# A change to a kernel

A Trainium2 kernel in raw Bass. Each change is traced through the code before it is run; then its result is given, and at the end why.

## The inputs

From the reference program:

~~~python
D_MODEL = 2048
BATCH = 1
SEQ = 256
DEPTH = 1
DEC_BATCH = 8
DEC_SEQ = 4
PAST_LEN = 2048
PAGE_SIZE = 128
N_BRANCH = 3
BRANCH_W = 3 * D_MODEL // 8
DK_A = 128
DV_A = 128
H_A = BRANCH_W // DV_A
CONV_W = 4
CHUNK_A = 64
DK_B = 64
DV_B = 128
H_B = BRANCH_W // DV_B
GLA_RANK = 16
GLA_NORMALIZER = 16.0
CHUNK_B = 16
N_C = 64
H_C = BRANCH_W // N_C
DECAY_LORA = 64
AAA_LORA = 64
GATE_LORA = 128
GN_EPS = 64e-5
D_FF = 5504
NORM_EPS = 1e-6
QKV_A = 2 * H_A * DK_A + H_A * DV_A
A_COLS = (QKV_A, H_A * DV_A, H_A, H_A)
B_COLS = (H_B * DK_B, H_B * DK_B, H_B * DV_B, H_B * DV_B, GLA_RANK)
C_COLS = (BRANCH_W, BRANCH_W, BRANCH_W, DECAY_LORA, AAA_LORA, GATE_LORA)
N_A = sum(A_COLS)
N_B = sum(B_COLS)
N_CC = sum(C_COLS)
N_GATE = N_BRANCH * D_MODEL
IN_COLS = (N_A, N_B, N_CC, N_GATE)
N_IN = sum(IN_COLS)
kernel_name = 'hybrid_gdn_gla_rwkv7_macaron_step'
~~~

The reference program's inputs, by name, type and shape:

~~~text
x_prompt: float32 [1, 256, 2048]
x_sample: float32 [8, 4, 2048]
state_gdn: float32 [1, 8, 6, 128, 128]
state_gdn_conv: float32 [1, 8, 3, 2304]
state_gla: float32 [1, 8, 6, 64, 128]
state_rwkv: float32 [1, 8, 12, 64, 64]
state_rwkv_shift: float32 [1, 8, 1, 2560]
w_in: float32 [1, 2048, 14108]
conv_a: float32 [1, 4, 2304]
a_log: float32 [1, 6]
dt_bias: float32 [1, 6]
gdn_norm: float32 [1, 128]
gla_gk_up: float32 [1, 16, 384]
gla_gk_bias: float32 [1, 384]
gla_norm: float32 [1, 128]
rwkv_mu: float32 [1, 2560]
rwkv_w0: float32 [1, 768]
rwkv_w_up: float32 [1, 64, 768]
rwkv_a0: float32 [1, 768]
rwkv_a_up: float32 [1, 64, 768]
rwkv_g_up: float32 [1, 128, 768]
rwkv_k_k: float32 [1, 768]
rwkv_k_a: float32 [1, 768]
rwkv_r_k: float32 [1, 768]
rwkv_ln_w: float32 [1, 768]
rwkv_ln_b: float32 [1, 768]
w_branch: float32 [1, 3, 768, 2048]
w_out: float32 [1, 2048, 2048]
norm_ff1: float32 [1, 2048]
w_ff1_up: float32 [1, 2048, 11008]
w_ff1_down: float32 [1, 5504, 2048]
norm_mix: float32 [1, 2048]
norm_ff2: float32 [1, 2048]
w_ff2_up: float32 [1, 2048, 11008]
w_ff2_down: float32 [1, 5504, 2048]
norm_final: float32 [2048]
~~~

## The kernel

This version passes the check below. Parts that the changes do not touch are left out, as marked.

~~~python
import math
from contextlib import ExitStack
import concourse.bass as bass
from concourse import mybir
F32 = mybir.dt.float32
F32R = mybir.dt.float32r
ALU = mybir.AluOpType
ACT = mybir.ActivationFunctionType
ADD, SUB, MUL = ALU.add, ALU.subtract, ALU.mult
P = 128
D = 2048
KD = D // P
TP, NSEQ, TS = 256, 8, 4
NT = TP + NSEQ * TS
FF = 5504
FT = FF // P
HALVES = (22, 21)
BW = 768
BT = BW // P
RANK, DLORA = 16, 64
N_A, N_B, N_C = 3084, 2320, 2560
COL_BA, COL_B, COL_LOW, COL_C = 3072, N_A, N_A + 2304, N_A + N_B
COL_GATE = N_A + N_B + N_C
EPS = 1e-6
GN_EPS = 64e-5
CP, CS = 32, TS
BLOCKS = ((0, 128, CP), (128, 128, CP), (256, 32, CS))
GAP = 3
SEQW = TP + GAP
PW = SEQW + NSEQ * (TS + GAP)
CW = (TP // CP) * (CP + 1) + NSEQ * (CS + 1)
RING = 4
SLOT = 1024
AHEAD = 2
R_FF1, R_MIX, R_FF2, R_FIN, R_MU, R_W0, R_A0, R_KK, R_KA, R_RK, R_LNW, R_LNB, R_GDN, R_GLA = (
    0, 16, 32, 48, 64, 84, 90, 96, 102, 108, 114, 120, 126, 127)
R_BIAS = 72
def plan():
    ph = []
    def add(name, per_body, times, groups):
        ph.append(dict(name=name, n=per_body, times=times, groups=groups))
    def ff(f):
        for h, tiles in enumerate(HALVES):
            add(f"up{f}{h}", 8, tiles // 2, 2)
            if tiles % 2:
                add(f"up{f}{h}t", 4, 1, 1)
            add(f"down{f}{h}", tiles, 2, 4)
# ... lines 48 to 57 left out
    use, group = [0] * RING, 2
# ... lines 59 to 62 left out
        use = [u + p["times"] * c for u, c in zip(use, p["per"])]
        group += p["times"] * p["groups"]
    return {p["name"]: p for p in ph}
PLAN = plan()
ORDER = list(PLAN)
WOVEN = ("inA", "inB", "inBt", "gate")
WOVEN_SLOTS = [(name, it, s) for name in WOVEN for it in range(PLAN[name]["times"])
               for s in range(PLAN[name]["n"])]
GROUPS_A = PLAN["inB"]["group0"] - PLAN["inA"]["group0"]
GROUPS_B = PLAN["gate"]["group0"] - PLAN["inB"]["group0"]
GROUPS_G = PLAN["branch"]["group0"] - PLAN["gate"]["group0"]
def build(nc, i, o):
    ctx = ExitStack()
    with ctx:
        base = (nc.sbuf_base + 63) // 64 * 64
        class Map:
            def __init__(self, at, end):
                self.at, self.end = (at + 31) // 32 * 32, end
            def __call__(self, name, shape, dt=F32):
                t = nc.alloc_sbuf_tensor_at(name, shape, dt, offset=self.at)
                n = 4
                for s in shape[1:]:
                    n *= s
                self.at += (n + 31) // 32 * 32
                assert self.at <= self.end, (name, self.at, self.end)
                return t
        fixed = Map(base, nc.sbuf_usable_end)
        x = fixed("x", [P, KD, NT])
        xh = fixed("xh", [P, KD, NT], F32R)
# ... lines 92 to 98 left out
        par1 = fixed("par1", [P, P])
        par2 = fixed("par2", [P, 75])
        low = fixed("low", [P, 2, NT])
# ... lines 102 to 116 left out
        hidh = hid("hidh", [P, HALVES[0], NT], F32R)
        hidl = hid("hidl", [P, HALVES[0], NT], F32R)
# ... lines 119 to 123 left out
        YB, YA, YC = 0, BT, 2 * BT
        BRANCHES, Y_OF = (0, 2, 1), (YA, YC, YB)
# ... lines 126 to 131 left out
        work = tmp("work", [P, 2, NT])
        prodt = tmp("prodt", [P, 2, NT])
        sq = tmp("sq", [P, 2, NT])
        rstd = tmp("rstd", [P, NT])
        normed = tmp("normed", [P, 2, NT])
# ... lines 137 to 139 left out
        projA = nc.dram_tensor("projA", (P, 24, PW), F32, kind="Internal").ap()
        projB = nc.dram_tensor("projB", (P, 18, NT), F32, kind="Internal").ap()
        gatesD = nc.dram_tensor("gatesD", (P, 3, KD * NT), F32, kind="Internal").ap()
        ps = ctx.enter_context(nc.psum_tensor("ps", [P, 8, 512], F32))
        sems = {}
        def sem(name):
            if name not in sems:
                sems[name] = ctx.enter_context(nc.semaphore(name))
            return sems[name]
# ... lines 149 to 151 left out
        multiplied = [sem(f"multiplied{q}") for q in range(RING)]
        acc_empty = sem("acc_empty")
        gate_ready = sem("gate_ready")
# ... lines 155 to 162 left out
        def source(name, s, it):
# ... lines 164 to 182 left out
            return w_branch[:, n, 3 * r:3 * r + 3, bass.ds((2 * it + pair) * 256, 256)], 3
        def use(p, s, it):
            q = s % RING
            return it * p["per"][q] + (p["base"][q] + s // RING)
        def ahead(p, s, it):
            s += AHEAD
            if s < p["n"]:
                return s % RING, use(p, s, it)
            s -= p["n"]
            return s, it * p["per"][s] + (p["base"][s] + p["per"][s])
        def turns(eng, p, body, unrolled=False):
            if p["times"] == 1 or unrolled:
                for it in range(p["times"]):
                    body(it)
            else:
                with eng.Fori(0, p["times"]) as it:
                    body(it)
        LAST = ORDER[-1]
        NORMED = ("up00", "low", "up10")
        WOVEN_REST = 4 * len(WOVEN_SLOTS)
        woven = {}
        def woven_units(engine, units):
            at = woven.get(engine, 0)
            woven[engine] = min(at + units, WOVEN_REST)
            return [divmod(u, 4) for u in range(at, woven[engine])]
        def sp_program(sp):
# ... lines 209 to 211 left out
            for name in ORDER:
                p = PLAN[name]
                def body(it):
                    for s in range(p["n"]):
                        q = s % RING
                        src, kk = source(name, s, it)
                        if kk > 1 and len(src.shape) == 4:
                            dst = raw[:, q, :].rearrange("p (k c n) -> p k c n", k=kk, c=2)
                            parts = [(dst[:, :, c, :], src[:, :, c, :]) for c in range(2)]
                        elif kk == 1:
                            f, h = int(name[4]), int(name[5])
                            parts = [(raw[:, q, c:c + 512],
                                      w_down[f][:, h * HALVES[0] + s, bass.ds(it * 1024 + c, 512)])
                                     for c in (0, 512)]
                        else:
                            dst = raw[:, q, 0:kk * 256].rearrange("p (k n) -> p k n", k=kk)
                            parts = [(dst[:, a:b, :], src[:, a:b, :]) for a, b in ((kk // 2, kk), (0, kk // 2))]
                        sp.wait_ge(lo_ready[q], use(p, s, it) + 1)
                        for dst, src in parts:
                            sp.dma_start(dst, src).then_inc(landed[q], 16)
                        if name == "branch" and s % 6 == 3:
                            pair = s // 6
                            sp.wait_ge(sem("B_whole"), 1)
                            sp.wait_ge(sem("kept_stored"), 16 * (GROUPS_A + GROUPS_B + GROUPS_G))
                            sp.wait_ge(acc_empty, it * 6 + (p["group0"] + 3 * pair - 3))
                            sp.dma_start(gates[:, pair, :, :],
                                         gatesD[:, :, bass.ds(it * (4 * NT) + 2 * pair * NT, 2 * NT)]).then_inc(sem("gates_landed"), 16)
# ... lines 239 to 246 left out
        def pe_program(pe):
            def three(out, q, col, rh, rl, start, stop):
                w, wl = hi[:, q, col:col + P], lo[:, q, col:col + P]
                pe.matmul(out, w, rh, start=start, stop=False)
                pe.matmul(out, w, rl, start=False, stop=False)
                return pe.matmul(out, wl, rh, start=False, stop=stop)
            def phase(name):
# ... lines 254 to 256 left out
                def body(it):
                    for s in range(p["n"]):
                        q = s % RING
                        pe.wait_ge(lo_ready[q], use(p, s, it) + 2)
                        if down:
                            for m in range(8):
                                g = it * 4 + (p["group0"] + m // 2)
                                if s == 0 and m % 2 == 0:
                                    pe.wait_ge(acc_empty, g - 3)
                                mm = three(ps[:, m, 0:NT], q, m * P, hidh[:, s, :], hidl[:, s, :],
                                           s == 0, s == p["n"] - 1)
                            mm.then_inc(multiplied[q], 1)
                            continue
                        size = 2 if br else 4
                        g, r = s // size, s % size
                        G = it * p["groups"] + (p["group0"] + g)
                        if r == 0:
                            pe.wait_ge(acc_empty, G - 1)
                        if s < 4 and name in NORMED:
                            pe.wait_ge(sem("xn_ready"), KD * NORMED.index(name) + 4 * (s + 1))
                        if name == "out" and s < 4:
                            pe.wait_ge(sem("merged_ready"), 2 * s + 2)
                        if br:
                            y0 = Y_OF[g % 3] + 3 * r
                            if s < 6:
                                pe.wait_ge(sem("y_ready"), 3 * (s + 1))
                            for k in range(3):
                                for c in range(2):
                                    mm = three(ps[:, g % 2 * 2 + c, 0:NT], q, (2 * k + c) * P,
                                               yh[:, y0 + k, :], yl[:, y0 + k, :],
                                               r == 0 and k == 0, r == 1 and k == 2)
                        else:
                            for k in range(4):
                                for c in range(2):
                                    mm = three(ps[:, g % 2 * 2 + c, 0:NT], q,
                                               (2 * k + c) * P, xh[:, 4 * r + k, :], xl[:, 4 * r + k, :],
                                               r == 0 and k == 0, r == 3 and k == 3)
                        mm.then_inc(multiplied[q], 1)
                turns(pe, p, body)
            def weave(units):
                for j, k in woven_units("pe", units):
                    name, it, s = WOVEN_SLOTS[j]
                    p, q, r = PLAN[name], s % RING, s % 4
                    if k == 0 and r == 0:
                        pe.wait_ge(acc_empty, p["group0"] + it * p["groups"] + s // 4)
                    if k == 0:
                        pe.wait_ge(lo_ready[q], use(p, s, it) + 2)
                    for c in range(2):
                        mm = three(ps[:, 6 + c, 0:NT], q, (2 * k + c) * P, xh[:, 4 * r + k, :],
                                   xl[:, 4 * r + k, :], r == 0 and k == 0, r == 3 and k == 3)
                    if k == 3:
                        mm.then_inc(multiplied[q], 1)
            pe_setup(pe)
            for name in ORDER:
                if name in NORMED:
                    pe_norm(pe, NORMED.index(name))
                if name in WOVEN:
                    continue
                if name.startswith("down"):
# ... lines 316 to 323 left out
            for kq in range(4):
                for b, (t0, n, _) in enumerate(BLOCKS):
                    r = 3 * kq + b
                    pe.wait_ge(sem("final_ready"), 4 * (kq + 1))
                    if r >= 4:
                        pe.wait_ge(sem("rows_out"), r - 3)
# ... lines 330 to 333 left out
        def hidden_before(name):
            f, h = int(name[4]), int(name[5])
            return f * FT + (HALVES[0] if h == 0 else FT)
        def pe_setup(pe):
            for q in range(RING):
                pe.nop().then_inc(multiplied[q], 1)
            pe.wait_ge(sem("consts"), 1)
            pe.wait_ge(sem("prow_landed"), PROWS * 16)
            pe.transpose(ps[:, 0, 0:P], prow[:, 0, :], ident[:, :])
            pe.transpose(ps[:, 1, 0:75], prow[0:75, 1, :], ident[0:75, 0:75]).then_inc(sem("par_turned"), 1)
            pe.wait_ge(sem("x_landed"), 48)
            for b, (t0, n, _) in enumerate(BLOCKS):
                for kq in range(4):
                    r = 4 * b + kq
                    if r >= 4:
                        pe.wait_ge(sem("x_copied"), r - 3)
                    for k in range(4):
                        mm = pe.transpose(ps[:, 2 + r % 4, k * P:k * P + n],
                                          xrow[0:n, b, (4 * kq + k) * P:(4 * kq + k + 1) * P],
                                          ident[0:n, 0:n])
                    mm.then_inc(sem("x_turned"), 1)
        def pe_norm(pe, n):
            for k in range(KD):
                pe.wait_ge(sem("sq_ready"), n * KD + k + 1)
                pe.matmul(ps[:, 7, 0:NT], ones[:, :], sq[:, k % 2, :], start=k == 0,
                          stop=k == KD - 1).then_inc(sem("sq_used"), 1)
        def act_program(act):
            def split(place):
                q, u = place
                act.wait_ge(landed[q], (u + 1) * 32)
                act.wait_ge(multiplied[q], u + 1)
                act.activation(hi[:, q, :], raw[:, q, :], ACT.Copy).then_inc(hi_ready[q], 1)
            def phase(name):
                p = PLAN[name]
                size = {"up": 4, "do": p["n"], "br": 2}.get(name[0:2], 4)
                def body(it):
                    for s in range(p["n"]):
                        q = s % RING
                        if not (name == LAST and it == 1 and s + AHEAD >= p["n"]):
                            split(ahead(p, s, it))
                        if (s + 1) % size:
                            continue
                        g = s // size
                        G = it * p["groups"] + (p["group0"] + g)
                        if name.startswith("up"):
                            act.wait_ge(multiplied[q], use(p, s, it) + 2)
                            act.activation(work[:, 0, :], ps[:, g % 2 * 2, 0:NT],
                                           ACT.Silu).then_inc(gate_ready, 1)
                            act.wait_ge(acc_empty, G + 1)
                            m = HALVES[int(name[3])] - 1 if name.endswith("t") else it * 2 + g
                            act.activation(hidh[:, bass.ds(m, 1), :], prodt[:, 0:1, :],
                                           ACT.Copy).then_inc(hid_hi, 1)
                        if name == "branch" and g % 3 == 0:
                            act.wait_ge(sem("gates_landed"), it * 32 + 16 * (g // 3 + 1))
                            gg = gates[:, g // 3, :, :]
                            act.activation(gg, gg, ACT.Sigmoid).then_inc(gate_ready, 1)
                        if name == "branch" and g % 3 == 2:
                            act.wait_ge(sem("gated"), it * 4 + 2 * (g // 3 + 1))
                            pair = bass.ds((it * 2 + g // 3) * 2, 2)
                            act.activation(xh[:, pair, :], merged[:, pair, :], ACT.Copy).then_inc(sem("merged_hi"), 1)
                turns(act, p, body, name == LAST)
            def weave(units):
                for j, k in woven_units("act", units):
                    name, it, s = WOVEN_SLOTS[j]
                    p, q = PLAN[name], s % RING
                    if k == 0:
                        split(ahead(p, s, it))
                    if k < 3 or s % 4 < 3:
                        continue
                    g = it * p["groups"] + s // 4
                    G = p["group0"] + g
                    n = G - PLAN["inA"]["group0"]
                    act.wait_ge(multiplied[q], use(p, s, it) + 2)
                    if n:
                        act.wait_ge(sem("kept_stored"), 16 * n)
                    else:
                        act.wait_ge(sem("consts"), 2)
                    if name == "inA":
                        act.activation(kept[:, :, GAP:SEQW], ps[:, 6:8, 0:TP], ACT.Copy)
                        act.activation(kept[:, :, SEQW:PW].rearrange("p c (b t) -> p c b t", t=GAP + TS)[:, :, :, GAP:],
                                       ps[:, 6:8, TP:NT].rearrange("p c (b t) -> p c b t", t=TS),
                                       ACT.Copy).then_inc(acc_empty, 1)
                        dst, src = projA[:, 2 * g:2 * g + 2, :], kept[:, :, :]
                    else:
                        act.activation(kept[:, :, 0:NT], ps[:, 6:8, 0:NT], ACT.Copy).then_inc(acc_empty, 1)
                        m = n - GROUPS_A
                        dst = (projB[:, 2 * m:2 * m + 2, :] if name != "gate" else
                               gatesD[:, g // 8, g % 8 * 2 * NT:(g % 8 * 2 + 2) * NT].rearrange("p (c t) -> p c t", c=2))
                        src = kept[:, :, 0:NT]
                    act.wait_ge(acc_empty, G + 1)
                    act.dma_start(dst, src).then_inc(sem("kept_stored"), 16)
            act_setup(act)
# ... lines 426 to 441 left out
        def act_split(act, src, dst, n, done):
            for k in range(n):
                act.activation(dst[:, k, :], src[:, k, :], ACT.Copy).then_inc(done, 1)
        def act_setup(act):
            pass
        def act_norm(act, n):
            groups = (2, PLAN["low"]["group0"], PLAN["up10"]["group0"],
                      PLAN[LAST]["group0"] + 8)[n]
            act.wait_ge(acc_empty, groups)
            if n == 0:
                act.wait_ge(sem("x_copied"), 12)
            for k in range(KD):
                if n or k > 1:
                    act.wait_ge(sem("sq_used"), n * KD + k - 1)
                act.activation(sq[:, k % 2, :], x[:, k, :], ACT.Square).then_inc(sem("sq_ready"), 1)
            act.wait_ge(sem("ms_ready"), n + 1)
            act.activation(rstd[:, :], rstd[:, :], ACT.Sqrt).then_inc(sem("root_ready"), 1)
            if n == 3:
                return
            for k in range(KD):
                act.wait_ge(sem("normed_ready"), n * KD + k + 1)
                act.activation(xh[:, k, :], normed[:, k % 2, :], ACT.Copy).then_inc(sem("xn_hi"), 1)
        def dve_program(dve):
            def split(place):
                q, u = place
                dve.wait_ge(hi_ready[q], u + 1)
                dve.tensor_tensor(lo[:, q, :], raw[:, q, :], hi[:, q, :].bitcast(F32),
                                  SUB).then_inc(lo_ready[q], 1)
            def phase(name):
                p = PLAN[name]
                size = {"up": 4, "do": p["n"], "br": 2}.get(name[0:2], 4)
                def body(it):
                    for s in range(p["n"]):
# ... lines 475 to 480 left out
                        G = it * p["groups"] + (p["group0"] + g)
                        if name.startswith("up"):
                            f, h = int(name[2]), int(name[3])
                            m = HALVES[h] - 1 if name.endswith("t") else it * 2 + g
                            F = f * FT + h * HALVES[0] + m
                            dve.wait_ge(multiplied[q], use(p, s, it) + 2)
                            dve.wait_ge(gate_ready, F + (KD // 2 * f + 1))
                            dve.tensor_tensor(prodt[:, 0, :], work[:, 0, :], ps[:, g % 2 * 2 + 1, 0:NT],
                                              MUL).then_inc(acc_empty, 1)
                            dve.wait_ge(hid_hi, F + 1)
                            dve.tensor_tensor(hidl[:, bass.ds(m, 1), :], prodt[:, 0:1, :],
                                              hidh[:, bass.ds(m, 1), :].bitcast(F32),
                                              SUB).then_inc(hid_lo, 1)
                        elif name.startswith("down"):
                            dve.wait_ge(multiplied[q], use(p, s, it) + 2)
                            for j in range(4):
                                xx = x[:, bass.ds(it * 8 + 2 * j, 2), :]
                                dve.scalar_tensor_tensor(xx, ps[:, 2 * j:2 * j + 2, 0:NT], 0.5, xx,
                                                         MUL, ADD).then_inc(acc_empty, 1)
                        elif name == "out":
                            dve.wait_ge(multiplied[q], use(p, s, it) + 2)
                            xx = x[:, bass.ds((it * 2 + g) * 2, 2), :]
                            dve.tensor_tensor(xx, ps[:, g % 2 * 2:g % 2 * 2 + 2, 0:NT], xx,
                                              ADD).then_inc(acc_empty, 1)
                        elif name == "low":
                            dve.wait_ge(multiplied[q], use(p, s, it) + 2)
                            dve.tensor_copy(low[:, :, :], ps[:, 0:2, 0:NT]).then_inc(acc_empty, 1)
                        elif name.startswith("in"):
                            m = (it * 2 + g) * 2
                            dve.wait_ge(multiplied[q], use(p, s, it) + 2)
                            b = g % 2 * 2
                            dve.tensor_copy(proj[:, bass.ds(m, 2), GAP:SEQW], ps[:, b:b + 2, 0:TP])
                            for c in range(2):
                                cp = dve.tensor_copy(
                                    proj[:, bass.ds(m + c, 1), SEQW:PW].rearrange(
                                        "p o (b t) -> p (o b) t", t=GAP + TS)[:, :, GAP:],
                                    ps[:, b + c, TP:NT].rearrange("p (b t) -> p b t", t=TS))
                            cp.then_inc(acc_empty, 1)
                        elif name == "branch":
                            n, m = g % 3, (it * 2 + g // 3) * 2
# ... lines 521 to 541 left out
            def weave(units):
                for j, k in woven_units("dve", units):
                    name, it, s = WOVEN_SLOTS[j]
                    if k == 3:
                        split(ahead(PLAN[name], s, it))
# ... lines 547 to 569 left out
        def dve_setup(dve):
            for q in range(RING):
                dve.nop().then_inc(lo_ready[q], 1)
            dve.wait_ge(sem("par_turned"), 1)
            dve.tensor_copy(par1[:, :], ps[:, 0, 0:P]).then_inc(acc_empty, 1)
            dve.tensor_copy(par2[:, :], ps[:, 1, 0:75]).then_inc(acc_empty, 1)
            for b, (t0, n, _) in enumerate(BLOCKS):
                for kq in range(4):
                    r = 4 * b + kq
                    dve.wait_ge(sem("x_turned"), r + 1)
                    dve.tensor_copy(x[:, 4 * kq:4 * kq + 4, t0:t0 + n],
                                    ps[:, 2 + r % 4, :].rearrange("p (k t) -> p k t", k=4)[:, :, 0:n]
                                    ).then_inc(sem("x_copied"), 1)
        def dve_norm(dve, n):
            dve.wait_ge(sem("sq_used"), KD * (n + 1))
            dve.tensor_scalar(rstd[:, :], ps[:, 7, 0:NT], 1.0 / D, EPS, MUL, ADD).then_inc(sem("ms_ready"), 1)
            dve.wait_ge(sem("root_ready"), n + 1)
            dve.reciprocal(rstd[:, :], rstd[:, :]).then_inc(sem("rstd_ready"), 1)
            dve.wait_ge(sem("rstd_ready"), n + 1)
            gain = (R_FF1, R_MIX, R_FF2, R_FIN)[n]
            for k in range(KD):
                if n == 3:
                    dve.scalar_tensor_tensor(x[:, k, :], x[:, k, :], par1[:, gain + k:gain + k + 1],
                                             rstd[:, :], MUL, MUL).then_inc(sem("final_ready"), 1)
                    continue
                if k > 1:
                    dve.wait_ge(sem("xn_ready"), n * KD + k - 1)
                dve.scalar_tensor_tensor(normed[:, k % 2, :], x[:, k, :], par1[:, gain + k:gain + k + 1],
                                         rstd[:, :], MUL, MUL).then_inc(sem("normed_ready"), 1)
                if k:
                    xn_low(dve, n, k - 1)
            if n < 3:
                xn_low(dve, n, KD - 1)
        def xn_low(dve, n, k):
            dve.wait_ge(sem("xn_hi"), n * KD + k + 1)
            dve.tensor_tensor(xl[:, k, :], normed[:, k % 2, :], xh[:, k, :].bitcast(F32),
                              SUB).then_inc(sem("xn_ready"), 1)
        class Steps:
            def __init__(self, eng, name):
                self.eng, self.name, self.n, self.done, self.needed = eng, name, 0, {}, {}
            def link(self, ins):
                self.n += 1
                ins.then_inc(sem(self.name), 1)
                self.eng.wait_ge(sem(self.name), self.n)
            def mark(self, ins, step):
                self.done[step] = self.done.get(step, 0) + 1
                ins.then_inc(sem(step), 1)
                if self.name != "pe_chain":
                    self.eng.wait_ge(sem(step), self.done[step])
            def need(self, step, by=1):
                self.needed[step] = self.needed.get(step, 0) + by
                self.eng.wait_ge(sem(step), self.needed[step])
        steps = {}
        def on(eng, name):
            if name not in steps:
                steps[name] = Steps(eng, name)
            return steps[name]
        y_c = y_at + YC * NT * 4
        y_a = y_at + YA * NT * 4
        proj = Map(arena0, y_c)("proj", [P, 24, PW])
        NEG = -math.exp(-0.5)
        def kind(b):
            t0, n, c = BLOCKS[b]
            return mk[b // 2], n, c, n // c, t0, (0, 4 * (CP + 1), 8 * (CP + 1))[b]
# ... lines 634 to 638 left out
        def recur_tiles(m, n, tag, ft, last):
            t = {}
            for k in ("m16", "off", "mt", "m2", "m2t", "tt"):
                t[k] = m(f"{k}{tag}", [P, 6, n])
            for k in last:
                t[k] = m(f"{k}{tag}", [P, 6, n])
            return t
        def maps_C(n, tag):
# ... lines 647 to 665 left out
            if n == P:
                t["s"] = m("sC", [P, 2, 3, P])
                t["so"] = f("soC", [P, 3, 64])
            else:
                t["sd"] = m("sdC", [P, NSEQ, P])
                t["s0"] = m("s0C", [P, NSEQ, P])
                t["um"] = m("umC", [32, NSEQ, P])
# ... lines 673 to 690 left out
        psf = ps[:, :, :].rearrange("p a b -> p (a b)")
        def region(r, n, m, rows=None):
            rows = slice(0, n) if rows is None else rows
            return psf[rows, r * 1024:(r + 1) * 1024].rearrange("p (h t) -> p h t", t=P)[:, 0:6, 0:m]
        def cell(r, q, n, m):
            return ps[0:n, 2 * r + q // 4, q % 4 * P:q % 4 * P + m]
        def parity(r, par, n, m):
            return ps[0:n, 2 * r + par, :].rearrange("p (h t) -> p h t", t=P)[:, 0:3, 0:m]
        def bc(ap, axis, size):
            ap = ap.unsqueeze(axis)
            shape = list(ap.shape)
            shape[axis] = size
            return ap.to_broadcast(shape)
        SOLVE = {P: (2, 3, 3, 3, 2, 2, 2), 32: (1, 1, 1)}
        def pe_solve(pe, t, n, weave):
            e = on(pe, "pe_chain")
            units = iter(SOLVE[n])
            I = ident[0:n, 0:n]
# ... lines 709 to 713 left out
            def square(a, at, second=True):
                for q in range(6):
                    mm = pe.matmul(cell(0, q, n, n), t[at][0:n, q, :], t[a][0:n, q, :], start=True, stop=True)
                if second:
                    for q in range(6):
                        mm = pe.matmul(cell(1, q, n, n), t[a][0:n, q, :], t[at][0:n, q, :], start=True, stop=True)
                return mm
            def extend(a):
                for q in range(6):
                    mm = pe.matmul(cell(2, q, n, n), t[a][0:n, q, :], t["tt"][0:n, q, :], start=True, stop=True)
                return mm
# ... lines 725 to 754 left out
        def dve_solve(dve, t, n, weave):
            e = on(dve, "dve_chain")
            units = iter(SOLVE[n])
            T = lambda k: t[k][0:n, :, :]
# ... lines 759 to 791 left out
        U = dict(start=8, feat=6, hist=16, shift=80, lora=4, kk=6, prod=8, tok=2, wz=2, z=1, scz=0, sco=2, s0t=1, ssz=1, sso=3,
# ... lines 793 to 816 left out
            def load_sd(p):
                for par in range(2):
                    pool.dma_start(ts["sd"][64 * par:64 * par + 64, :, 64 * par:64 * par + 64],
                                   i["state_rwkv"][0, :, 2 * p + par].rearrange("b v k -> v b k")).then_inc(sem("C_sd"), 16)
# ... lines 821 to 988 left out
        def chunks(ap, c):
            return ap.rearrange("p h (j t) -> p h j t", t=c)
        def cums(cs, p0, b, tiles=3):
            _, n, c, nch, _, c0 = kind(b)
            v = cs[:, p0:p0 + tiles, c0:c0 + nch * (c + 1)].rearrange("p h (j t) -> p h j t", t=c + 1)
            rep = lambda k: v[:, :, :, k:k + 1].to_broadcast([P, tiles, nch, c])
            return v[:, :, :, 1:], v[:, :, :, 0:c], rep(c // 2), rep(c), v[:, :, :, c]
# ... lines 996 to 1054 left out
        def act_norm_tail(e, act, tag, sq_):
            e.need("fin_eps")
            e.link(act.activation(sq_[:, :, :], sq_[:, :, :], ACT.Ln))
            e.mark(act.activation(sq_[:, :, :], sq_[:, :, :], ACT.Exp, scale=-0.5), "fin_rs")
        def dve_mixC(dve, weave):
# ... lines 1060 to 1069 left out
            for k in range(20):
# ... lines 1071 to 1073 left out
                W = PW - GAP
# ... lines 1075 to 1107 left out
            for b in range(3):
# ... lines 1109 to 1113 left out
                for g in range(2):
                    p0 = 3 * g
                    inc, exc, mid, end, _ = cums(csC, p0, b)
                    C = lambda k: chunks(t[k][:, :, :], c)
                    A = lambda k: t[k][:, :, :]
# ... lines 1119 to 1160 left out
                    if n == P:
                        for j in range(nch):
                            u = slice(CP * j, CP * j + CP)
                            e.need("sc_z")
                            e.mark(dve.tensor_tensor(t["z"][u, :, :], ps[u, 0, 0:3 * P].rearrange("p (h t) -> p h t", t=P),
                                                     t["zb"][u, :, :], ADD), "sc_z_kept")
                            weave(U["scz"])
                            e.need("sc_os")
                            for par in range(2):
                                h = slice(64 * par, 64 * par + 64)
                                s = t["s"][h, g, :, h]
                                e.link(dve.tensor_tensor(s, s, t["pl"][h, :, j:j + 1].to_broadcast([64, 3, 64]), MUL))
                                ins = dve.tensor_tensor(s, ps[h, 4, 0:3 * P].rearrange("p (h t) -> p h t", t=P)[:, :, h], s, ADD)
                                if par:
                                    e.mark(ins, "sc_s_kept")
                                else:
# ... lines 1177 to 1224 left out
            Y = ybuf[:, YC:YC + 6, :]
# ... lines 1226 to 1256 left out
        def maps_A(n, tag):
# ... lines 1258 to 1271 left out
            t["pl"] = m("pl" + tag, [P, 6, 8])
            if n == P:
                t["s"] = m("sA", [P, 6, P])
            else:
                for k in range(2):
                    t["s0", k] = m(f"s0A{k}", [P, NSEQ, P])
                t["um"] = m("umA", [32, NSEQ, P])
# ... lines 1279 to 1308 left out
            def load(h):
                pool.dma_start(t["s0", h % 2][:, :, :], src(h)).then_inc(sem(f"{tag}_s0_{h % 2}"), 16)
# ... lines 1311 to 1411 left out
        def pe_head_norm(e, pe, tag, sq_):
            e.need("hn_sq")
            for h in range(6):
                mm = pe.matmul(ps[:, h, 0:NT], ones[:, :], sq_[:, h, :], start=True, stop=True)
            e.mark(mm, "hn_sum")
# ... lines 1417 to 1468 left out
        def dve_mixA(dve, weave):
# ... lines 1470 to 1484 left out
            W = PW - GAP
# ... lines 1486 to 1514 left out
            for b in range(3):
# ... lines 1516 to 1520 left out
                R = lambda k: t[k][0:n, :]
                T = lambda k: t[k][0:n, :, 0:n]
# ... lines 1523 to 1565 left out
                if n == P:
                    for j in range(nch):
                        u = slice(CP * j, CP * j + CP)
                        e.need("sc_z")
                        e.mark(dve.tensor_tensor(t["z"][u, :, :], region(0, n, P, u), t["zb"][u, :, :], ADD), "sc_z_kept")
                        weave(U["ascz"])
                        e.need("sc_os")
                        s = t["s"][:, :, :]
                        e.link(dve.tensor_tensor(s, s, t["pl"][:, :, j:j + 1].to_broadcast([P, 6, P]), MUL))
                        e.mark(dve.tensor_tensor(s, region(1, P, P), s, ADD), "sc_s_kept")
                        weave(U["asco"])
                else:
                    for h in range(6):
# ... lines 1579 to 1586 left out
                        e.link(dve.tensor_tensor(s0, s0, bc(t["pl"][:, h, :], 2, P), MUL))
# ... lines 1588 to 1597 left out
        def dve_head_norm(e, dve, tag, sq_, gate, y0, gain, meanwhile=None):
            Y = ybuf[:, y0:y0 + 6, :]
            e.mark(dve.tensor_tensor(sq_[:, :, :], Y, Y, MUL), "hn_sq")
            e.need("hn_sum")
            e.mark(dve.tensor_scalar(sq_[:, :, :], ps[:, 0:6, 0:NT], 1.0 / P, EPS, MUL, ADD), "fin_eps")
            if meanwhile:
                meanwhile(0, 2 * BT)
            e.need("fin_rs")
            e.link(dve.scalar_tensor_tensor(Y, Y, par1[:, gain:gain + 1], sq_[:, :, :], MUL, MUL))
            e.link(dve.tensor_tensor(Y, Y, gate, MUL))
# ... lines 1608 to 1616 left out
        def maps_B(n, tag):
# ... lines 1618 to 1623 left out
            t["pl"] = m("pl" + tag, [P, 3, 8])
            if n == P:
                t["s"] = m("sB", [P, 3, P])
            else:
                for k in range(2):
                    t["s0", k] = m(f"s0B{k}", [P, NSEQ, P])
                t["vm"] = m("vmB", [32, 2, NSEQ, P])
# ... lines 1631 to 1752 left out
        Y_ORDER = [y + k for y in Y_OF for k in range(BT)]
        def split_y(act, tiles):
            for k in tiles:
                act.activation(yh[:, k, :], ybuf[:, k, :], ACT.Copy).then_inc(sem("y_hi"), 1)
        def dve_mixB(dve, weave):
# ... lines 1758 to 1773 left out
            for b in range(3):
# ... lines 1775 to 1782 left out
                C = lambda k: chunks(t[k][:, :, :], c)
                A = lambda k: t[k][:, :, :]
# ... lines 1785 to 1800 left out
                e.need("B_tok_kept")
                if n == P:
                    for j in range(nch):
                        e.need("sc_os")
                        s = t["s"][:, :, :]
                        e.link(dve.tensor_tensor(s, s, t["pl"][:, :, j:j + 1].to_broadcast([P, 3, P]), MUL))
                        e.mark(dve.tensor_tensor(s, ps[:, 3, 0:3 * P].rearrange("p (h t) -> p h t", t=P), s, ADD), "sc_s_kept")
                        weave(U["bsco"])
                else:
                    for p in range(3):
# ... lines 1811 to 1819 left out
                        e.link(dve.tensor_tensor(s0, s0, bc(t["pl"][:, p, :], 2, P), MUL))
# ... lines 1821 to 1832 left out
            def rest(k0, k1):
                for k in range(k0, k1):
                    y = Y_ORDER[k]
                    dve.wait_ge(sem("y_hi"), k + 1)
                    dve.tensor_tensor(yl[:, y, :], ybuf[:, y, :], yh[:, y, :].bitcast(F32), SUB).then_inc(sem("y_ready"), 1)
# ... lines 1838 to 1847 left out
        PROWS = len(vectors) + 2
        def pool_program(pool):
            made = [0]
            def chain(ins):
                made[0] += 1
                ins.then_inc(sem("pool_chain"), 1)
                pool.wait_ge(sem("pool_chain"), made[0])
            def keep(t, conds, fill=0.0):
                for cond, b0, pattern, mult in conds:
                    chain(pool.affine_select(out=t, in_=t, compare_op=cond, fill=fill, base=b0,
                                             pattern=pattern, channel_multiplier=mult))
            GE = ALU.is_ge
# ... lines 1860 to 1896 left out
        def _(sp):
            sp_program(sp)
        @block.gpsimd
        def _(pool):
            pool_program(pool)
        @block.scalar
        def _(act):
            act_program(act)
        @block.vector
        def _(dve):
            dve_program(dve)
        @block.tensor
        def _(pe):
            pe_program(pe)
INS = ["x_prompt", "x_sample", "state_gdn", "state_gdn_conv", "state_gla", "state_rwkv", "state_rwkv_shift",
# ... lines 1912 to 1915 left out
OUTS = [("y_prompt", (1, TP, D)), ("y_sample", (NSEQ, TS, D)),
# ... lines 1917 to 1921 left out
def kernel(**inputs):
# ... lines 1923 to 1926 left out
    arrays, ins, outs = {}, {}, {}
    for name in INS:
        a = np.ascontiguousarray(inputs[name])
        arrays[f"in_{name}"] = a
        ins[name] = nc.dram_tensor(f"in_{name}", a.shape, mybir.dt.from_np(a.dtype), kind="ExternalInput").ap()
    for name, shape in OUTS:
        outs[name] = nc.dram_tensor(f"out_{name}", shape, F32, kind="ExternalOutput").ap()
# ... lines 1934 to 1937 left out
~~~

## The check

Each version is built for the chip and then run in the instruction-level simulator with its race detector on. The run must end, and the outputs must be finite and agree with the reference within bounds. A version can fail by a data race, a semaphore race, a deadlock, NaN or inf, wrong values, a read of memory that it has not written, or a refusal by the build. The simulator fills memory that was never written with NaN and refuses most reads of bytes that still belong to an earlier tile. The race detector takes semaphore waits and drains, with what follows from them, as order. Queue order serves between TensorE's matmuls and transposes, except in the row-tile case below; on another engine it does not order a compute instruction's write after an earlier compute instruction's read, whatever the distance. It also counts as data races, when nothing orders them, two engines on one PSUM bank and 32-partition quadrant, reads included; two matmuls from different row tiles of one tiling mode into one bank and quadrant; and two Pool instructions in which different Q7 cores both read or both write the same 16 partitions, the cores being counted from each operand's start partition. A wait on an engine's compute instruction covers its earlier compute instructions. Most reads of SBUF or PSUM bytes last written under another tensor's name are refused, padding included.

## Change 1, to the kernel above

~~~diff
--- before.py
+++ after.py
@@ -195,10 +195,17 @@
                 for it in range(p["times"]):
                     body(it)
             else:
-                with eng.Fori(0, p["times"]) as it:
+                first = 0
+                if p["name"] in LATE_NORM:
+                    body(0)
+                    first = 1
+                with eng.Fori(first, p["times"]) as it:
                     body(it)
         LAST = ORDER[-1]
         NORMED = ("up00", "low", "up10")
+        LATE_NORM = ("up00", "up10")
+        def late(name, it, s):
+            return name in LATE_NORM and isinstance(it, int) and it == 0 and s == 3
         WOVEN_REST = 4 * len(WOVEN_SLOTS)
         woven = {}
         def woven_units(engine, units):
@@ -292,6 +299,8 @@
                                                (2 * k + c) * P, xh[:, 4 * r + k, :], xl[:, 4 * r + k, :],
                                                r == 0 and k == 0, r == 3 and k == 3)
                         mm.then_inc(multiplied[q], 1)
+                        if late(name, it, s):
+                            pe_norm(pe, NORMED.index(name))
                 turns(pe, p, body)
             def weave(units):
                 for j, k in woven_units("pe", units):
@@ -308,8 +317,8 @@
                         mm.then_inc(multiplied[q], 1)
             pe_setup(pe)
             for name in ORDER:
-                if name in NORMED:
-                    pe_norm(pe, NORMED.index(name))
+                if name == "low":
+                    pe_norm(pe, 1)
                 if name in WOVEN:
                     continue
                 if name.startswith("down"):
@@ -376,12 +385,15 @@
                         g = s // size
                         G = it * p["groups"] + (p["group0"] + g)
                         if name.startswith("up"):
-                            act.wait_ge(multiplied[q], use(p, s, it) + 2)
-                            act.activation(work[:, 0, :], ps[:, g % 2 * 2, 0:NT],
-                                           ACT.Silu).then_inc(gate_ready, 1)
-                            act.wait_ge(acc_empty, G + 1)
+                            if late(name, it, s):
+                                act_root(act, NORMED.index(name))
+                            f, h = int(name[2]), int(name[3])
+                            F = f * FT + h * HALVES[0] + (HALVES[h] - 1 if name.endswith("t") else it * 2 + g)
+                            act.wait_ge(sem("gate_scaled"), F + 1)
+                            act.activation(work[:, 1, :], work[:, 0, :], ACT.Silu).then_inc(gate_ready, 1)
+                            act.wait_ge(sem("prod_ready"), F + 1)
                             m = HALVES[int(name[3])] - 1 if name.endswith("t") else it * 2 + g
-                            act.activation(hidh[:, bass.ds(m, 1), :], prodt[:, 0:1, :],
+                            act.activation(hidh[:, bass.ds(m, 1), :], prodt[:, 1:2, :],
                                            ACT.Copy).then_inc(hid_hi, 1)
                         if name == "branch" and g % 3 == 0:
                             act.wait_ge(sem("gates_landed"), it * 32 + 16 * (g // 3 + 1))
@@ -450,17 +462,31 @@
             act.wait_ge(acc_empty, groups)
             if n == 0:
                 act.wait_ge(sem("x_copied"), 12)
+            def high(k):
+                act.wait_ge(sem("normed_ready"), n * KD + k + 1)
+                act.activation(xh[:, k, :], normed[:, k % 2, :], ACT.Copy).then_inc(sem("xn_hi"), 1)
+            if n in (0, 2):
+                for k in range(KD):
+                    high(k)
+                for k in range(2):
+                    act_square(act, n, k)
+                return
             for k in range(KD):
-                if n or k > 1:
-                    act.wait_ge(sem("sq_used"), n * KD + k - 1)
-                act.activation(sq[:, k % 2, :], x[:, k, :], ACT.Square).then_inc(sem("sq_ready"), 1)
+                act_square(act, n, k)
+            act_root(act, n)
+            if n == 1:
+                for k in range(KD):
+                    high(k)
+        def act_square(act, n, k):
+            if n or k > 1:
+                act.wait_ge(sem("sq_used"), n * KD + k - 1)
+            act.activation(sq[:, k % 2, :], x[:, k, :], ACT.Square).then_inc(sem("sq_ready"), 1)
+        def act_root(act, n):
+            if n in (0, 2):
+                for k in range(2, KD):
+                    act_square(act, n, k)
             act.wait_ge(sem("ms_ready"), n + 1)
             act.activation(rstd[:, :], rstd[:, :], ACT.Sqrt).then_inc(sem("root_ready"), 1)
-            if n == 3:
-                return
-            for k in range(KD):
-                act.wait_ge(sem("normed_ready"), n * KD + k + 1)
-                act.activation(xh[:, k, :], normed[:, k % 2, :], ACT.Copy).then_inc(sem("xn_hi"), 1)
         def dve_program(dve):
             def split(place):
                 q, u = place
@@ -483,12 +509,19 @@
                             f, h = int(name[2]), int(name[3])
                             m = HALVES[h] - 1 if name.endswith("t") else it * 2 + g
                             F = f * FT + h * HALVES[0] + m
+                            if late(name, it, s):
+                                dve_root(dve, NORMED.index(name))
                             dve.wait_ge(multiplied[q], use(p, s, it) + 2)
+                            dve.tensor_tensor(work[:, 0, :], ps[:, g % 2 * 2, 0:NT], rstd[:, :],
+                                              MUL).then_inc(sem("gate_scaled"), 1)
+                            dve.tensor_tensor(prodt[:, 0, :], ps[:, g % 2 * 2 + 1, 0:NT], rstd[:, :],
+                                              MUL).then_inc(acc_empty, 1)
+                            dve.wait_ge(acc_empty, G + 1)
                             dve.wait_ge(gate_ready, F + (KD // 2 * f + 1))
-                            dve.tensor_tensor(prodt[:, 0, :], work[:, 0, :], ps[:, g % 2 * 2 + 1, 0:NT],
-                                              MUL).then_inc(acc_empty, 1)
+                            dve.tensor_tensor(prodt[:, 1, :], work[:, 1, :], prodt[:, 0, :],
+                                              MUL).then_inc(sem("prod_ready"), 1)
                             dve.wait_ge(hid_hi, F + 1)
-                            dve.tensor_tensor(hidl[:, bass.ds(m, 1), :], prodt[:, 0:1, :],
+                            dve.tensor_tensor(hidl[:, bass.ds(m, 1), :], prodt[:, 1:2, :],
                                               hidh[:, bass.ds(m, 1), :].bitcast(F32),
                                               SUB).then_inc(hid_lo, 1)
                         elif name.startswith("down"):
@@ -581,25 +614,37 @@
                                     ps[:, 2 + r % 4, :].rearrange("p (k t) -> p k t", k=4)[:, :, 0:n]
                                     ).then_inc(sem("x_copied"), 1)
         def dve_norm(dve, n):
+            if n in (1, 3):
+                dve_root(dve, n)
+            elif n:
+                dve.wait_ge(acc_empty, PLAN["up10"]["group0"])
+            else:
+                dve.wait_ge(sem("x_copied"), 12)
+            gain = (R_FF1, R_MIX, R_FF2, R_FIN)[n]
+            for k in range(KD):
+                gk = par1[:, gain + k:gain + k + 1]
+                if n == 3:
+                    dve.scalar_tensor_tensor(x[:, k, :], x[:, k, :], gk,
+                                             rstd[:, :], MUL, MUL).then_inc(sem("final_ready"), 1)
+                    continue
+                if k > 1:
+                    dve.wait_ge(sem("xn_ready"), n * KD + k - 1)
+                if n == 1:
+                    dve.scalar_tensor_tensor(normed[:, k % 2, :], x[:, k, :], gk,
+                                             rstd[:, :], MUL, MUL).then_inc(sem("normed_ready"), 1)
+                else:
+                    dve.tensor_scalar(normed[:, k % 2, :], x[:, k, :], gk, None,
+                                      MUL).then_inc(sem("normed_ready"), 1)
+                if k:
+                    xn_low(dve, n, k - 1)
+            if n < 3:
+                xn_low(dve, n, KD - 1)
+        def dve_root(dve, n):
             dve.wait_ge(sem("sq_used"), KD * (n + 1))
             dve.tensor_scalar(rstd[:, :], ps[:, 7, 0:NT], 1.0 / D, EPS, MUL, ADD).then_inc(sem("ms_ready"), 1)
             dve.wait_ge(sem("root_ready"), n + 1)
             dve.reciprocal(rstd[:, :], rstd[:, :]).then_inc(sem("rstd_ready"), 1)
             dve.wait_ge(sem("rstd_ready"), n + 1)
-            gain = (R_FF1, R_MIX, R_FF2, R_FIN)[n]
-            for k in range(KD):
-                if n == 3:
-                    dve.scalar_tensor_tensor(x[:, k, :], x[:, k, :], par1[:, gain + k:gain + k + 1],
-                                             rstd[:, :], MUL, MUL).then_inc(sem("final_ready"), 1)
-                    continue
-                if k > 1:
-                    dve.wait_ge(sem("xn_ready"), n * KD + k - 1)
-                dve.scalar_tensor_tensor(normed[:, k % 2, :], x[:, k, :], par1[:, gain + k:gain + k + 1],
-                                         rstd[:, :], MUL, MUL).then_inc(sem("normed_ready"), 1)
-                if k:
-                    xn_low(dve, n, k - 1)
-            if n < 3:
-                xn_low(dve, n, KD - 1)
         def xn_low(dve, n, k):
             dve.wait_ge(sem("xn_hi"), n * KD + k + 1)
             dve.tensor_tensor(xl[:, k, :], normed[:, k % 2, :], xh[:, k, :].bitcast(F32),
@@ -666,6 +711,7 @@
             if n == P:
                 t["s"] = m("sC", [P, 2, 3, P])
                 t["so"] = f("soC", [P, 3, 64])
+                t["sw"] = Map(startC + 3 * 6 * n * 4, y_c)("swC", [P, 3, P])
             else:
                 t["sd"] = m("sdC", [P, NSEQ, P])
                 t["s0"] = m("s0C", [P, NSEQ, P])
@@ -1164,13 +1210,16 @@
                             e.need("sc_z")
                             e.mark(dve.tensor_tensor(t["z"][u, :, :], ps[u, 0, 0:3 * P].rearrange("p (h t) -> p h t", t=P),
                                                      t["zb"][u, :, :], ADD), "sc_z_kept")
+                            for par in range(2):
+                                h = slice(64 * par, 64 * par + 64)
+                                e.link(dve.tensor_tensor(t["sw"][h, :, h], t["s"][h, g, :, h],
+                                                         t["pl"][h, :, j:j + 1].to_broadcast([64, 3, 64]), MUL))
                             weave(U["scz"])
                             e.need("sc_os")
                             for par in range(2):
                                 h = slice(64 * par, 64 * par + 64)
                                 s = t["s"][h, g, :, h]
-                                e.link(dve.tensor_tensor(s, s, t["pl"][h, :, j:j + 1].to_broadcast([64, 3, 64]), MUL))
-                                ins = dve.tensor_tensor(s, ps[h, 4, 0:3 * P].rearrange("p (h t) -> p h t", t=P)[:, :, h], s, ADD)
+                                ins = dve.tensor_tensor(s, ps[h, 4, 0:3 * P].rearrange("p (h t) -> p h t", t=P)[:, :, h], t["sw"][h, :, h], ADD)
                                 if par:
                                     e.mark(ins, "sc_s_kept")
                                 else:
@@ -1272,6 +1321,7 @@
             t["pl"] = m("pl" + tag, [P, 6, 8])
             if n == P:
                 t["s"] = m("sA", [P, 6, P])
+                t["sw"] = Map(startA + 3 * 6 * n * 4, y_a)("swA", [P, 6, P])
             else:
                 for k in range(2):
                     t["s0", k] = m(f"s0A{k}", [P, NSEQ, P])
@@ -1568,11 +1618,11 @@
                         u = slice(CP * j, CP * j + CP)
                         e.need("sc_z")
                         e.mark(dve.tensor_tensor(t["z"][u, :, :], region(0, n, P, u), t["zb"][u, :, :], ADD), "sc_z_kept")
+                        s, sw = t["s"][:, :, :], t["sw"][:, :, :]
+                        e.link(dve.tensor_tensor(sw, s, t["pl"][:, :, j:j + 1].to_broadcast([P, 6, P]), MUL))
                         weave(U["ascz"])
                         e.need("sc_os")
-                        s = t["s"][:, :, :]
-                        e.link(dve.tensor_tensor(s, s, t["pl"][:, :, j:j + 1].to_broadcast([P, 6, P]), MUL))
-                        e.mark(dve.tensor_tensor(s, region(1, P, P), s, ADD), "sc_s_kept")
+                        e.mark(dve.tensor_tensor(s, region(1, P, P), sw, ADD), "sc_s_kept")
                         weave(U["asco"])
                 else:
                     for h in range(6):
@@ -1624,6 +1674,7 @@
             t["pl"] = m("pl" + tag, [P, 3, 8])
             if n == P:
                 t["s"] = m("sB", [P, 3, P])
+                t["sw"] = m("swB", [P, 3, P])
             else:
                 for k in range(2):
                     t["s0", k] = m(f"s0B{k}", [P, NSEQ, P])
@@ -1801,10 +1852,10 @@
                 e.need("B_tok_kept")
                 if n == P:
                     for j in range(nch):
+                        s, sw = t["s"][:, :, :], t["sw"][:, :, :]
+                        e.link(dve.tensor_tensor(sw, s, t["pl"][:, :, j:j + 1].to_broadcast([P, 3, P]), MUL))
                         e.need("sc_os")
-                        s = t["s"][:, :, :]
-                        e.link(dve.tensor_tensor(s, s, t["pl"][:, :, j:j + 1].to_broadcast([P, 3, P]), MUL))
-                        e.mark(dve.tensor_tensor(s, ps[:, 3, 0:3 * P].rearrange("p (h t) -> p h t", t=P), s, ADD), "sc_s_kept")
+                        e.mark(dve.tensor_tensor(s, ps[:, 3, 0:3 * P].rearrange("p (h t) -> p h t", t=P), sw, ADD), "sc_s_kept")
                         weave(U["bsco"])
                 else:
                     for p in range(3):
~~~

### Trace

1. Hunks in order:
- `turns`: peels trip 0 for `up00`, `up10`; adds `LATE_NORM`, `late`.
- PE: `pe_norm` moves from before phases 0 and 2 to after slot 3's matmuls of trip 0 (bank 7, `sq`). Only `low` keeps it in front.
- ACT up: calls `act_root`, waits `gate_scaled`, Silu from `work[:,0]` to `work[:,1]`, waits `prod_ready`, reads `prodt[:,1]`.
- `act_norm`: for n 0 and 2, 16 copies to `xh`, then squares 0 and 1; the rest goes to `act_root`.
- DVE up: `dve_root`, two PSUM evacuations scaled by `rstd`, product in `prodt[:,1]`.
- `dve_norm`: gain only for n 0 and 2; new waits on `acc_empty` or `x_copied`.
- Mixers C, A, B: the decayed state goes to `sw`, before the `sc_os` need. `swC` and `swA` are placed at fixed offsets, `swB` comes from the map.

2. Peeled loop. `up00` has 22//2 = 11 trips: `body(0)`, then `Fori(1, 11)`. Slot uses are affine in `it`, so trip 1 continues them. `late` is true only for integer 0 and s = 3. `LATE_NORM` is bound before any engine program calls `turns`. `up01` has 10 trips and `up01t` one; neither is named.

3. Can the late norm deadlock? On trip 0, printed ACT code splits slots 2, 3, 4, 5 at s = 0..3. Slot 4 reuses q = 0 and needs PE's slot 0; slot 5 needs PE's slot 1. PE reaches both before `pe_norm`. PE then waits `sq_ready` 1 and 2, supplied by the two early squares. ACT's `act_root` square 2 waits `sq_used` 1, square 15 waits 14; PE supplies them. DVE waits `sq_used` 16, posts `ms_ready` 1; ACT posts `root_ready` 1; DVE finishes `rstd`. DVE's own slot-5 split needs only ACT's split, issued before the root. No cycle appears here.

4. Same count for n = 2: early squares wait `sq_used` 31 and 32, both met by norm 1; square 2 waits 33; DVE waits 48. For n = 1 and 3 all 16 squares precede `act_root`, which skips its own loop. Counts agree.

5. Is `xh` ready without the root? DVE writes `normed` by `tensor_scalar`, ACT copies under `normed_ready`, DVE makes `xl`, PE waits `xn_ready` 4, 8, 12, 16. For k > 1 the wait on `xn_ready` orders reuse of the two `normed` halves. At n = 0, `x_copied` 12 covers DVE's copies of `x` and its earlier `par1`. At n = 2, `acc_empty` at `group0` covers the last `out` add and PE's last reads of `xh`, `xl`.

6. Algebra. The RMS factor depends on the token, the free column of each product. Multiplying both projections by `rstd[:,:]` before Silu and the product is exact apart from rounding. Rows are summed over all partitions by `ones`, so every partition holds the factor.

7. PSUM. Group 0 uses banks 0 and 1, group 1 banks 2 and 3, `pe_norm` bank 7. At n = 0 the x transposes used banks 2 to 5, drained before `xn_ready`. ACT no longer touches up banks. `acc_empty` is posted by the second DVE read, and a wait on it covers the first. Group 2 has G = 4 and waits 3: two setup posts plus group 0. DVE's bank 7 read in `dve_root` precedes group 0's post, hence precedes the down phase's bank 7 write. At n = 2 PE has passed the `acc_empty` gates for earlier bank 7 readers.

8. Up buffers, F = 0 then 1. Silu waits `gate_scaled` 1, DVE waits `gate_ready` 1, ACT waits `prod_ready` 1, DVE waits `hid_hi` 1. Could group 1 overwrite `work[:,0]` early? Its Silu reader is covered by `gate_ready`. `prodt[:,0]` was read by the product, and `hid_hi` follows ACT's `prod_ready` wait. `prodt[:,1]` was read by the `hidl` subtraction with no direct wait; the next group's `wait_ge(acc_empty, G + 1)` covers a later DVE instruction, hence that read. `work[:,1]` is rewritten only after the next `gate_scaled`, posted after the product. For f = 1 the threshold adds 8; the branch sigmoids post 4 trips x 2 = 8. The last F + 1 is 86 on each new semaphore.

9. Does `rstd` survive? It is a `tmp` tile beside `work` and `prodt`, now read through `up01t`. Printed writers of `rstd` are only `dve_root` and the Sqrt. The rewrite at n = 1 follows reads ordered by the `acc_empty` self-waits.

10. Operands. `tensor_scalar` takes a `[P,1]` pointer in SBUF. Each new up `tensor_tensor` has at most one PSUM input; the Trainium skill permits one on VectorE. The C slices start all operands at partition 0 or 64 together, so the quadrant hazard does not arise.

11. Mixer C. `swC` needs 3*128*4 = 1536 bytes at `startC` + 9216. A recurrence tile takes 6*128*4 = 3072, so if `startC` is where they begin, this is the first half of `m2`. `sc_z` comes from PE after the solve that consumes `m2`; the next solve must rewrite `m2` before reading. Every `sw` write is linked, the add reads exactly the slices written, and `sc_s_kept` is waited. The definition of `startC`, the tile users and the sample prefetch times are left out.

12. Mixer A. `swA` takes 3072 bytes, exactly one such tile, under the same condition. The add into `s` remains behind `sc_os`, so PE's read of the old state is protected; computing `sw` only reads `s`. After the `sc_s_kept` self-wait, chunk 1 reads the new `s`. The last chunk of four behaves the same way.

13. Mixer B is the thinner place: `sw` reads `s` and `pl` before `sc_os`, with no `sc_z`. Chunk 0 has `e.need("B_tok_kept")` directly in front; later chunks have `sc_s_kept`. Who initialises `s` and who writes `pl` is in left-out lines, so a race is possible but not shown. `swB` adds 1536 bytes per partition; the map total cannot be formed.

14. Weighing. Counts, banks and buffer reuse close in the feed-forward change. Residual risks are the early B read and the overlay under `swC`/`swA`, neither shown faulty. The riskiest closed access is the rewrite of `prodt[:,1]`, closed by `dve.wait_ge(acc_empty, G + 1)`. The forecast is a pass.

Verdict before the run: it passes the check (chance of passing: 72 in 100).

### Result

The version passed the check.

## Why change 1 passed

A near version failed with a data race:

~~~text
RaceCondition: Single-core race (core 0)
READ(x_49) without proper synchronization with prior op WRITE(x_49) which is DVE instruction #11, but this READ is only synchronized with DVE instructions through #10.
Prior Instruction I-5722 : DVE TensorCopy wait:S[x_turned]>=9 out=[dt.float32@x_49_set+256:[[4608, 128], [288, 4], [1, 32]]] in=[dt.float32@ps_set+1024:[[4096, 128], [128, 4], [1, 32]]]  update:S[x_copied]++1
[cut]
~~~

From that version to this one (the hunks that bear on the fault; 7 others are left out):

~~~diff
--- before.py
+++ after.py
@@ -617,4 +617,8 @@
             if n in (1, 3):
                 dve_root(dve, n)
+            elif n:
+                dve.wait_ge(acc_empty, PLAN["up10"]["group0"])
+            else:
+                dve.wait_ge(sem("x_copied"), 12)
             gain = (R_FF1, R_MIX, R_FF2, R_FIN)[n]
             for k in range(KD):
~~~

The easiest place to break is `dve_norm` for n = 0 and 2. The old body began with `dve.wait_ge(sem("sq_used"), KD * (n + 1))`. Through PE and ACT, which itself waits `x_copied` 12 at n = 0, that wait ordered DVE's copies into `x` before DVE's own reads. The change moves it into `dve_root`, which now comes later.

For n = 0 the replacement is `dve.wait_ge(sem("x_copied"), 12)`. The near version lacks it. Its message names the `x` copy with wait `x_turned` >= 9, which is r = 8: after two parameter copies it is the 11th DVE compute instruction. Order through #10 fits PE's last `x_copied` wait, r - 3 = 8 at r = 11, returned to DVE by `x_turned` 12. The reader is not printed; likely it is the gain `tensor_scalar` on `x[:, 0, :]`, since ACT still waits `x_copied` 12.

The rule comes from the check and the message: DVE queue order alone does not order this read after the write. For n = 2, `dve.wait_ge(acc_empty, PLAN["up10"]["group0"])` does the same for the `out` adds; its absence alone was not run. The VectorE skill page reports stale same-engine reads, but also that one intervening DVE op removed them. Three copies follow r = 8, so harm on a chip is unclear.

The trace in hindsight. The forecast was right. Step 5 decided it: `x_copied` 12 for n = 0 and `acc_empty` at `group0` for n = 2 cover the writes of `x` before DVE reads them. It did not say that the removed `sq_used` wait had done this before. 

Step 8's reuse of `prodt[:,1]` holds on the printed lines, though step 14 ranks it above the `x` read that the near run shows to be fragile. Steps 11 to 13 rested on left-out lines: the placement of `swC` and `swA`, and the writers of `s` and `pl` in B. The pass settles those doubts for the simulator only.

To carry over. When a norm's reduction is deferred behind its consumer, list what the moved wait also ordered, here DVE's own earlier writes of `x`, and find a new wait for each before the first read.
